# A change to a kernel

A Trainium2 kernel in raw Bass. Each change is traced through the code before it is run; then its result is given, and at the end why.

## The inputs

From the reference program:

~~~python
D_MODEL = 1024
BATCH = 1
SEQ = 256
DEPTH = 2
GRID_W = 64
CTX_LEN = 256
EPS = 1e-6
ROPE_BASE = 10000.0
QBLOCK = 128
N_MOD = 6
MLA_HEADS = 4
MLA_Q_RANK = 256
MLA_KV_RANK = 128
MLA_NOPE = 64
MLA_ROPE = 32
MLA_V = 64
MLA_SCALE = (MLA_NOPE + MLA_ROPE) ** -0.5
SWA_HEADS = 4
SWA_KV_HEADS = 2
SWA_HEAD_DIM = 64
SWA_WINDOW = 128
SWA_SCALE = SWA_HEAD_DIM ** -0.5
DIFF_HEADS = 4
DIFF_QK = 32
DIFF_V = 64
DIFF_SCALE = DIFF_QK ** -0.5
POOL_WINDOWS = (2, 4, 8, 16)
POOL_GROUP = 64
MIX_A = MLA_HEADS * MLA_V
MIX_B = SWA_HEADS * SWA_HEAD_DIM
MIX_C = DIFF_HEADS * DIFF_V
MIX_D = len(POOL_WINDOWS) * POOL_GROUP
D_MIX = MIX_A + MIX_B + MIX_C + MIX_D
IN_SIZES = (MLA_Q_RANK, MLA_KV_RANK, MLA_ROPE,
            SWA_HEADS * SWA_HEAD_DIM, SWA_KV_HEADS * SWA_HEAD_DIM, SWA_KV_HEADS * SWA_HEAD_DIM,
            2 * DIFF_HEADS * DIFF_QK, 2 * DIFF_HEADS * DIFF_QK, DIFF_HEADS * DIFF_V,
            MIX_D)
D_IN = sum(IN_SIZES)
N_EXPERT_GROUPS = 4
D_EXPERT = 512
def setup_inputs(seed: int = 0) -> dict:
    key = jax.random.key(seed)
    ks = jax.random.split(key, 24)
    f32 = jnp.float32
    def nrm(k, shape, scale):
        return jax.random.normal(k, shape, f32) * scale
    return {
        "x": nrm(ks[0], (BATCH, SEQ, D_MODEL), 1.0),
        "c": nrm(ks[1], (BATCH, D_MODEL), 1.0),
        "ctx": nrm(ks[2], (BATCH, CTX_LEN, D_MODEL), 1.0),
        "c_ctx": nrm(ks[3], (D_MODEL,), 1.0),
        "ada_w": nrm(ks[4], (DEPTH, D_MODEL, N_MOD * D_MODEL), 0.5 * D_MODEL ** -0.5),
        "ada_b": nrm(ks[5], (DEPTH, N_MOD * D_MODEL), 0.02),
        "norm_g": 1.0 + nrm(ks[6], (DEPTH, 4, D_MODEL), 0.05),
        "w_in": nrm(ks[7], (DEPTH, D_MODEL, D_IN), D_MODEL ** -0.5),
        "mla_q_gain": 1.0 + nrm(ks[8], (DEPTH, MLA_Q_RANK), 0.05),
        "mla_kv_gain": 1.0 + nrm(ks[9], (DEPTH, MLA_KV_RANK), 0.05),
        "mla_w_uq": nrm(ks[10], (DEPTH, MLA_Q_RANK, MLA_HEADS * (MLA_NOPE + MLA_ROPE)), MLA_Q_RANK ** -0.5),
        "mla_w_ukv": nrm(ks[11], (DEPTH, MLA_KV_RANK, MLA_HEADS * (MLA_NOPE + MLA_V)), MLA_KV_RANK ** -0.5),
        "swa_sink": nrm(ks[12], (DEPTH, SWA_HEADS), 0.5),
        "diff_lambda": nrm(ks[13], (DEPTH, 4, DIFF_QK), 0.1),
        "diff_subln": 1.0 + nrm(ks[14], (DEPTH, DIFF_V), 0.05),
        "pool_w": nrm(ks[15], (DEPTH, len(POOL_WINDOWS), POOL_GROUP, POOL_GROUP), POOL_GROUP ** -0.5),
        "pool_scale": 1.0 + nrm(ks[16], (DEPTH, MIX_D), 0.1),
        "w_out": nrm(ks[17], (DEPTH, D_MIX, D_MODEL), D_MIX ** -0.5),
        "router_gw": nrm(ks[18], (DEPTH, D_MODEL, N_EXPERT_GROUPS), D_MODEL ** -0.5),
        "router_gb": nrm(ks[19], (DEPTH, N_EXPERT_GROUPS), 0.01),
        "router_ew": nrm(ks[20], (DEPTH, D_MODEL, N_EXPERTS), D_MODEL ** -0.5),
        "router_eb": nrm(ks[21], (DEPTH, N_EXPERTS), 0.01),
        "exp_w_gu": nrm(ks[22], (DEPTH, N_EXPERTS, D_MODEL, 2 * D_EXPERT), D_MODEL ** -0.5),
        "exp_w_down": nrm(ks[23], (DEPTH, N_EXPERTS, D_EXPERT, D_MODEL), D_EXPERT ** -0.5),
    }
def setup_inputs(seed=0):
    import zlib
    import numpy as np
    out = dict(_drawn_inputs(seed))
    spreads = {}
    factors = {'mla_kv_gain': 8.0,
     'swa_sink': 64.0,
     'router_gb': 3.499,
     'diff_subln': 5.161,
     'router_eb': 5.585}
    for name, (base, spread) in spreads.items():
        noise = np.random.default_rng([zlib.crc32(name.encode()), seed]).standard_normal(out[name].shape)
        drawn = base * np.exp(spread * noise) if base else spread * noise
        out[name] = jnp.asarray(drawn.astype(out[name].dtype))
    for name, factor in factors.items():
        out[name] = (out[name] * factor).astype(out[name].dtype)
    return out
~~~

## The kernel

This version passes the check below. Parts that the changes do not touch are left out, as marked.

~~~python
import concourse.bass as bass
from concourse import mybir
from contextlib import ExitStack
import numpy as np
F32 = mybir.dt.float32
BF16 = mybir.dt.bfloat16
I32 = mybir.dt.int32
ALU = mybir.AluOpType
ACT = mybir.ActivationFunctionType
AX = mybir.AxisListType
ds = bass.ds
P = 128
D = 1024
KD = D // P
SEQ = 256
NTOK = 512
DEPTH = 2
GRID_W = 64
EPS = 1e-6
HEADS = 4
MLA_NOPE, MLA_ROPE, MLA_V = 64, 32, 64
MLA_QK = MLA_NOPE + MLA_ROPE
MLA_SCALE = MLA_QK ** -0.5
SWA_D, SWA_WINDOW = 64, 128
SWA_SCALE = SWA_D ** -0.5
DIFF_QK = 32
# ... lines 27 to 33 stand in the diff
C_CQ, C_CKV, C_KR, C_BQ, C_BK, C_BV, C_DQ, C_DK, C_DV, C_U, C_END = (
# ... lines 35 to 92 left out
    def sem(self, name):
        if name not in self.sems:
            self.sems[name] = self.ctx.enter_context(self.nc.semaphore(name))
        return self.sems[name]
    def mark(self, family, *keys, by=1):
        self.count[family] = self.count.get(family, 0) + by
        for key in keys:
            assert key not in self.where, key
            self.where[key] = (family, self.count[family])
        return self.sem(family), by
    def name(self, family, key):
        self.where[key] = (family, self.count[family])
    def at(self, *key):
        if self.known is None:
            return self.sem("unknown"), 1
        family, n = self.known.where[key]
        return self.sem(family), n
# ... lines 110 to 116 left out
def hybrid_block(nc, A, out, known=None):
    ctx = ExitStack()
    with ctx:
        M = Marks(nc, ctx, known)
        mark, at, sem = M.mark, M.at, M.sem
        def sb(name, shape, dt=F32):
            return ctx.enter_context(nc.sbuf_tensor(name, shape, dt))
# ... lines 124 to 136 stand in the diff
        rows = R1[:, :].rearrange("p (t d) -> p t d", t=4)
        oT = R1[:, :].rearrange("p (k t) -> p k t", k=KD)
        mixT = hT
# ... lines 140 to 174 stand in the diff
        pa = sb("pa", [P, 2, PADW])
# ... lines 176 to 185 left out
        w_pool = sb("w_pool", [P, 2, P])
# ... lines 187 to 211 left out
        spos = sb("spos", [P, 2, 4], I32)
# ... lines 213 to 221 stand in the diff
        RING, B_SUM, B_ADA = 6, 6, 7
        def C(name, rows_=P):
            a, b = CST[name]
            return cst[0:rows_, a:b]
        ident = C("ident")
# ... lines 227 to 234 left out
        def units(L):
            return [(kind, qt, h) for kind in KINDS for qt in range(q_tokens(L) // P) for h in range(HEADS)]
        TILES = {"cq0": (0, 0), "cq1": (P, 0), "ckv": (C_CKV, 1), "kr": (C_KR, 1), "bk": (C_BK - C_BQ, 1), "bq0": (0, 0),
# ... lines 238 to 250 stand in the diff
        for i in range(4):
# ... lines 252 to 254 left out
        n_stage0 = len(items)
        items += [("in", 1, i) for i in range(4)] + [("out", 1, i) for i in range(2)]
        item_no = {it: n for n, it in enumerate(items)}
        def stage_source(it):
            kind, L, i = it
            if kind == "ada":
                r, kk = i // 4, i % 4
                return A["ada_w"][L].rearrange("(p k) n -> p k n", k=KD)[:, 2 * kk:2 * kk + 2, r * 2048:(r + 1) * 2048]
            if kind == "in":
# ... lines 264 to 272 stand in the diff
            return b[:, 0:KD * n].rearrange("p (k n) -> p k n", k=KD)
# ... lines 274 to 277 left out
        def _(pe):
# ... lines 279 to 352 left out
            def rotate(S, L, name, x, kind, lo, hi):
# ... lines 354 to 356 left out
                nc.tensor.matmul(t[lo:hi, 0:SEQ], r[lo:hi, lo:hi], x, start=True, stop=True)\
                    .then_inc(*mark(S, ("filled", "rot", L, name)))
# ... lines 359 to 365 stand in the diff
                for h in range(HEADS):
                    t = take("qa", L, h)
# ... lines 368 to 377 left out
                for j in range(2):
                    t = take("va", L, j)
                    for i in range(2):
                        tt = 2 * j + i
                        mm = nc.tensor.matmul(t[:, i * 256:(i + 1) * 256], ckv[:, tt * P:(tt + 1) * P], wv,
# ... lines 383 to 389 stand in the diff
                U, nq = units(L), q_tokens(L)
                ada, done = ada_plan(L), 0
                def scores(u):
                    kind, qt, h = U[u]
                    nk = NTOK if qt < 2 else SEQ
                    keys, qs = slice(NTOK - nk, NTOK), slice(qt * P, (qt + 1) * P)
                    if kind == "mla":
                        if qt == 0:
                            pe.wait_ge(*at("roped", L, f"qa{h}"))
# ... lines 399 to 405 stand in the diff
                            pe.wait_ge(*at("roped", L, "bq1"))
# ... lines 407 to 415 stand in the diff
                        if qt == 0 and h == 0:
                            pe.wait_ge(*at("dq_split", L, 1))
                            pe.wait_ge(*at("roped", L, "dk1"))
# ... lines 419 to 425 stand in the diff
# ... lines 426 to 430 left out
                def values(u):
                    kind, qt, h = U[u]
                    n, k0 = (4, 0) if qt < 2 else (2, 2)
                    pe.wait_ge(*at("probT", L, u))
                    if qt == 0 and h == 0:
# ... lines 436 to 443 stand in the diff
# ... lines 444 to 466 left out
                if ada:
                    ada_turn(S, 1, 2)
# ... lines 469 to 475 stand in the diff
                S, nq = f"pe_out{L}", q_tokens(L)
                pe.wait_ge(*at("mixT", L))
                for m in range(KD):
                    it = ("out", L, m // 4)
# ... lines 480 to 512 left out
                        mm = nc.tensor.matmul(t[:, tt * 16:tt * 16 + 16], C("before") if i == tt else ones[:, :],
                                              r16[:, 2, i, :], start=(i == 0), stop=(i == last))
                mm.then_inc(*mark(S, ("filled", "rk", L)))
            def experts(L):
# ... lines 517 to 563 stand in the diff
# ... lines 564 to 609 left out
        def _(act):
# ... lines 611 to 644 left out
            def copy(S, dst, job, n=NTOK, lo=0, hi=P, scale=1.0, keys=()):
                src = read(act, *job)[lo:hi, 0:n]
                a(dst, src, ACT.Copy, scale=scale).then_inc(*mark(S, ("read", *job), *keys))
            def project(L):
# ... lines 649 to 651 left out
                for j in range(2):
                    act.wait_ge(*at("read", f"cq{j}", L))
# ... lines 654 to 671 stand in the diff
                        act.wait_ge(*at("pads"))
                    else:
                        act.wait_ge(*at("dg", L - 1, j))
                    src = read(act, f"u{j}", L)
                    ns = nq // SEQ
                    a(up[j][:, 0:ns, 16:16 + SEQ], src[:, 0:nq].rearrange("p (s t) -> p s t", s=ns), ACT.Copy)\
                        .then_inc(*mark(S, ("read", f"u{j}", L)))
# ... lines 679 to 689 stand in the diff
                U, nq = units(L), q_tokens(L)
# ... lines 691 to 760 left out
# ... lines 761 to 784 stand in the diff
                    act.wait_ge(*at("y_sum", L, tt))
                    if tt == 0:
                        act.wait_ge(*at("tab", L))
# ... lines 788 to 846 left out
        def _(v):
# ... lines 848 to 859 left out
            def ada_columns(S, L, r):
# ... lines 861 to 871 left out
                elif r == 1:
                    tt_(amp[L][:, 1, :, :], mod[L][:, 16:24, :], gains(1), ALU.mult).then_inc(*mark(S, ("amp", L, 1)))
                else:
                    tt_(amp[L][:, 3, :, :], mod[L][:, 40:48, :], gains(3), ALU.mult)
# ... lines 876 to 882 stand in the diff
                tt_(rope_s[i][lo:hi, :], t, C("sin_" + kind)[lo:hi, :], ALU.mult).then_inc(*mark(S, ("read", "rot", L, name)))
                v.wait_ge(*at("read", "rot", L, name))
                v.wait_ge(*at("x_cos", L, name))
                tt_(x, rope_c[i][lo:hi, :], rope_s[i][lo:hi, :], ALU.add).then_inc(*mark(S, ("roped", L, name)))
            def latents(L):
# ... lines 888 to 893 left out
                stt(ckv, ckv, vecT[:, 68 + L:69 + L], rstd[:, :], ALU.mult, ALU.mult).then_inc(*mark(S, ("ckvn", L)))
# ... lines 895 to 908 stand in the diff
                U, nq = units(L), q_tokens(L)
                per = len(U) // 3
                ada = ada_plan(L)
# ... lines 912 to 997 left out
            def route(L):
                S, nt = f"v_route{L}", q_tokens(L) // P
                n = [0]
                def step(ins, *keys):
                    n[0] += 1
                    ins.then_inc(*mark(S, ("step", L, n[0]), *keys))
                    v.wait_ge(*at("step", L, n[0]))
# ... lines 1005 to 1058 left out
                step(nc.vector.tensor_copy(tabs[L][:, T_TOTAL:T_TOTAL + 1], e16[:, 2, 15:16]), ("tab", L))
# ... lines 1060 to 1062 left out
                for which in range(2):
                    step(tt_(r16[:, 4, 0:nt, :], r16[:, 3, 0:nt, :], r16[:, which, 0:nt, :], ALU.mult))
                    step(red(s1(11 + which), r16[:, 4, 0:nt, :], AX.X, ALU.add))
                    step(nc.vector.tensor_copy(spos[:, which, 0:nt], s1(11 + which)))
# ... lines 1067 to 1087 stand in the diff
                for tt in range(nt):
                    v.wait_ge(*at("y_gathered", L, tt))
                    ts(ya[:, tt, :], ya[:, tt, :], rs[:, 9, tt:tt + 1], None, ALU.mult).then_inc(*mark(S, ("y1", L, tt)))
# ... lines 1091 to 1149 left out
        def _(g_):
            gt = nc.gpsimd.tensor_tensor
            def cosines(L):
# ... lines 1153 to 1159 stand in the diff
                    if n >= 2:
                        g_.wait_ge(*at("roped", L, order[n - 2]))
                    gt(rope_c[n % 2][lo:hi, :], x, C("cos_" + kind)[lo:hi, :], ALU.mult).then_inc(*mark(S, ("x_cos", L, name)))
            def pooling(L, j):
                S, ns = f"g_pool{L}", q_tokens(L) // SEQ
                n = [0]
                def step(ins, *keys):
                    n[0] += 1
                    ins.then_inc(*mark(S, ("pstep", L, j, n[0]), *keys))
                    g_.wait_ge(*at("pstep", L, j, n[0]))
# ... lines 1170 to 1177 left out
                else:
# ... lines 1179 to 1185 stand in the diff
                step(gt(d[:, 0:ns, :], d[:, 0:ns, :], up[j][:, 0:ns, 16:16 + SEQ], ALU.subtract), ("dg", L, j))
            def route(L):
# ... lines 1188 to 1191 left out
                for which in range(2):
                    g_.wait_ge(*at("slot", L, which))
                    for tt in range(nt):
                        g_.indirect_dma_start(slot_tab[L], bass.IndirectOffsetOnAxis(ap=spos_t[:, 2, which * 4 + tt:which * 4 + tt + 1], axis=0),
# ... lines 1196 to 1221 stand in the diff
                    for which, dst in ((0, ya), (1, yb)):
                        g_.indirect_dma_start(dst[:, tt, :], None, y_rows,
                                              bass.IndirectOffsetOnAxis(ap=spos[:, which, tt:tt + 1], axis=0))\
                            .then_inc(*mark(f"dma_y{L}{tt}", *([("y_gathered", L, tt)] if which else []), by=16))
            nc.gpsimd.memset(zero_tab[:, :], 0).then_inc(*mark("g_start", ("zero_tab",)))
            nc.gpsimd.memset(zeros[:, :], 0.0).then_inc(*mark("g_start", ("zeros",)))
# ... lines 1228 to 1234 stand in the diff
            for L in range(DEPTH):
# ... lines 1236 to 1247 left out
        @block.sync
# ... lines 1249 to 1266 stand in the diff
                lo, hi = (0, n_stage0) if L == 0 else (n_stage0, len(items))
                if L:
                    sp.wait_ge(sem(f"y_done{L - 1}"), total)
# ... lines 1270 to 1274 left out
                for n in (hi - 2, hi - 1):
                    sp.wait_ge(*at("used", n))
                expert(L, 1, 1)()
# ... lines 1278 to 1289 stand in the diff
                sp.dma_start(out[0, tt * P:(tt + 1) * P, :], rows[:, tt, :]).then_inc(*mark("dma_out", by=16))
            sp.wait_ge(sem("dma_out"), 32)
# ... lines 1292 to 1312 left out
~~~

## The check

Each version is built for the chip and then run in the instruction-level simulator with its race detector on. The run must end, and the outputs must be finite and agree with the reference within bounds. A version can fail by a data race, a semaphore race, a deadlock, NaN or inf, wrong values, a read of memory that it has not written, or a refusal by the build. The simulator fills memory that was never written with NaN and refuses most reads of bytes that still belong to an earlier tile.

## Change 1, to the kernel above

~~~diff
--- before.py
+++ after.py
@@ -27,7 +27,8 @@
 DIFF_SCALE = DIFF_QK ** -0.5
 N_EXP, N_GRP, PER_GRP, F_EXP = 16, 4, 4, 512
 BLK = 64
-MAXBLK = (2 * NTOK + N_EXP * (BLK - 1)) // BLK + 2
+MAXBLK = (2 * NTOK + N_EXP * (BLK - 1)) // BLK
+COLS = MAXBLK + 3
 LAM_INIT = [0.8 - 0.6 * float(np.exp(-0.3 * L)) for L in range(DEPTH)]
 NEG = -1e30
 LN_EXP = "natural_log_exp_and_others"
@@ -124,13 +125,14 @@
         def scratch(name, shape, dt=F32):
             return nc.dram_tensor(name, shape, dt, kind="Internal").ap()
         h_rows = [scratch(f"h_rows{L}", (NTOK if L == 0 else SEQ, D)) for L in range(DEPTH)]
-        slot_tab = [scratch(f"slot_tab{L}", (BLK * MAXBLK, 1), I32) for L in range(DEPTH)]
-        y_rows = scratch("y_rows", (BLK * (MAXBLK - 1), D))
-        W = [sb(f"weights{i}", [P, 12 * D]) for i in range(2)]
+        slot_tab = [scratch(f"slot_tab{L}", (BLK * COLS, 1), I32) for L in range(DEPTH)]
+        y_rows = scratch("y_rows", (BLK * (MAXBLK + 1), D))
+        EXP_W = 12 * D
+        W = [sb(f"weights{i}", [P, EXP_W]) for i in range(2)]
         w_gu = [W[i][:, 0:8 * D].rearrange("p (k c h n) -> p k h c n", k=KD, c=2, h=2) for i in range(2)]
         w_gu_in = [W[i][:, 0:8 * D].rearrange("p (k n) -> p k n", k=KD) for i in range(2)]
         w_dn = [W[i][:, 8 * D:12 * D].rearrange("p (k n) -> p k n", k=4) for i in range(2)]
-        stage = [W[1][:, i * 4 * D:(i + 1) * 4 * D] for i in range(3)]
+        stages = [[W[1 - L % 2][:, i * 4 * D:(i + 1) * 4 * D] for i in range(3)] for L in range(DEPTH)]
         xT = sb("xT", [P, KD, NTOK])
         hT = sb("hT", [P, KD, NTOK])
         R1 = sb("R1", [P, 4 * D])
@@ -140,35 +142,34 @@
         def part(region, lo, n, s=None, **kw):
             a = region[:, lo:lo + n]
             return a.rearrange(s, **kw) if s else a
-        A0 = W[0]
+        places = {}
         o = 0
-        qa = part(A0, o, 4 * NTOK, "p (h t) -> p h t", h=4); o += 4 * NTOK
-        ka = part(A0, o, 4 * NTOK, "p (h t) -> p h t", h=4); o += 4 * NTOK
-        bq = part(A0, o, 2 * NTOK, "p (h t) -> p h t", h=2); o += 2 * NTOK
-        bk = part(A0, o, NTOK); o += NTOK
-        dq = part(A0, o, 4 * NTOK, "p (j v t) -> p j v t", j=2, v=2); o += 4 * NTOK
-        dk = part(A0, o, 2 * NTOK, "p (h t) -> p h t", h=2); o += 2 * NTOK
-        va = part(A0, o, 4 * 256, "p (t c) -> p t c", t=4); o += 4 * 256
-        bv = part(A0, o, 4 * P, "p (t c) -> p t c", t=4); o += 4 * P
-        dv = part(A0, o, 4 * 256, "p (t c) -> p t c", t=4); o += 4 * 256
-        dg = part(A0, o, 2 * NTOK, "p (j t) -> p j t", j=2); o += 2 * NTOK
-        assert o <= 12 * D
+        for name, n, s, kw in (("qa", 4 * NTOK, "p (h t) -> p h t", dict(h=4)), ("ka", 4 * NTOK, "p (h t) -> p h t", dict(h=4)),
+                               ("bq", 2 * NTOK, "p (h t) -> p h t", dict(h=2)), ("bk", NTOK, None, {}),
+                               ("dq", 4 * NTOK, "p (j v t) -> p j v t", dict(j=2, v=2)),
+                               ("dk", 2 * NTOK, "p (h t) -> p h t", dict(h=2)), ("va", 4 * 256, "p (t c) -> p t c", dict(t=4)),
+                               ("bv", 4 * P, "p (t c) -> p t c", dict(t=4)), ("dv", 4 * 256, "p (t c) -> p t c", dict(t=4)),
+                               ("dg", 2 * NTOK, "p (j t) -> p j t", dict(j=2))):
+            places[name] = [part(W[L % 2], o, n, s, **kw) for L in range(DEPTH)]
+            o += n
+        assert o <= EXP_W
+        qas, kas, bqs, bks, dqs, dks, vas, bvs, dvs, dgs = places.values()
         prob = [part(R1, i * NTOK, NTOK) for i in range(4)]
         probT = [part(R1, (4 + i) * NTOK, NTOK, "p (k q) -> p k q", k=4) for i in range(2)]
         rope_c = [part(R1, 6 * NTOK + i * SEQ, SEQ) for i in range(2)]
         rope_s = [part(R1, 7 * NTOK + i * SEQ, SEQ) for i in range(2)]
-        xg = R1[0:BLK, 0:D]
-        xgT = part(R1, D, KD * BLK, "p (k s) -> p k s", k=KD)
-        silu_g = part(R1, D + 512, 256)
-        act_rows = part(R1, D + 768, 256)
-        actT = part(R1, 2 * D, 256, "p (c s) -> p c s", c=2)
-        y_sb = part(R1, 2 * D + 256, 512)
+        xg_in = [R1[0:BLK, i * D:(i + 1) * D] for i in range(2)]
+        xg = R1[0:BLK, 2 * D:3 * D]
+        xgT = part(R1, 3 * D, KD * BLK, "p (k s) -> p k s", k=KD)
         ya = hT[:, :, :].rearrange("p k t -> p (k t)").rearrange("p (t d) -> p t d", t=4)
         yb = rows
         lat = sb("lat", [P, 4 * NTOK])
         cq = part(lat, 0, 2 * NTOK, "p (j t) -> p j t", j=2)
         ckv = part(lat, 2 * NTOK, NTOK)
         kr = part(lat, 3 * NTOK, NTOK)
+        y_sb = [part(lat, i * 512, 512) for i in range(2)]
+        silu_g, act_rows = (part(lat, 1024 + i * 256, 256) for i in range(2))
+        actT = part(lat, 1536, 256, "p (c s) -> p c s", c=2)
         om = [part(lat, i * 4 * 256, 4 * 256, "p (q c) -> p q c", q=4) for i in range(2)]
         PADW = 288
         up = [sb(f"up{j}", [P, 2, PADW]) for j in range(2)]
@@ -213,9 +214,9 @@
         spos_t = sb("spos_t", [P, 3, 8], I32)
         zeros = sb("zeros", [P, D // 2])
         tok_id = sb("tok_id", [P, 4], I32)
-        zero_tab = sb("zero_tab", [BLK, MAXBLK], I32)
-        slots = sb("slots", [BLK, MAXBLK], I32)
-        slot_col = sb("slot_col", [BLK, 1], I32)
+        zero_tab = sb("zero_tab", [BLK, COLS], I32)
+        slots = sb("slots", [BLK, COLS], I32)
+        slot_col = sb("slot_col", [BLK, 2], I32)
         tabs = [sb(f"tab{L}", [P, 64], I32) for L in range(DEPTH)]
         T_NB, T_START, T_CUM, T_TOTAL = 0, 16, 32, 48
         psum = ctx.enter_context(nc.psum_tensor("psum", [P, 8, 512], F32))
@@ -238,13 +239,14 @@
                  "bq1": (0, 0), "dq0": (0, 0), "dq1": (P, 0), "dk0": (C_DK - C_DQ, 1), "dk1": (C_DK - C_DQ + P, 1),
                  "u0": (C_U - C_DV, 0), "u1": (C_U - C_DV + P, 0)}
         VALUES = {"bv": (P, range(4)), "dv0": (256, range(2)), "dv1": (256, range(2, 4))}
-        ROPES = {"kr": (kr[64:96, 0:SEQ], "mla", 64, 96), "bk": (bk[:, 0:SEQ], "swa", 0, P)}
-        for j in range(2):
-            ROPES[f"bq{j}"] = (bq[:, j, 0:SEQ], "swa", 0, P)
-            ROPES[f"dq{j}"] = (dq[:, j, 0, 0:SEQ], "diff", 0, P)
-            ROPES[f"dk{j}"] = (dk[:, j, 0:SEQ], "diff", 0, P)
-        for h in range(HEADS):
-            ROPES[f"qa{h}"] = (qa[0:MLA_QK, h, 0:SEQ], "mla", 0, MLA_QK)
+        ROPES = [{"kr": (kr[64:96, 0:SEQ], "mla", 64, 96), "bk": (bks[L][:, 0:SEQ], "swa", 0, P)} for L in range(DEPTH)]
+        for L in range(DEPTH):
+            for j in range(2):
+                ROPES[L][f"bq{j}"] = (bqs[L][:, j, 0:SEQ], "swa", 0, P)
+                ROPES[L][f"dq{j}"] = (dqs[L][:, j, 0, 0:SEQ], "diff", 0, P)
+                ROPES[L][f"dk{j}"] = (dks[L][:, j, 0:SEQ], "diff", 0, P)
+            for i in range(HEADS):
+                ROPES[L][f"qa{i}"] = (qas[L][0:MLA_QK, i, 0:SEQ], "mla", 0, MLA_QK)
         items = []
         for i in range(4):
             items.append(("ada", 0, i))
@@ -264,9 +266,11 @@
                 a, b = IN_CHUNKS[i]
                 return A["w_in"][L].rearrange("(k p) n -> p k n", p=P)[:, :, a:b]
             return A["w_out"][L].rearrange("(k p) n -> p k n", p=P)[:, :, i * 512:(i + 1) * 512]
+        def stage_buffer(n):
+            return stages[0][n % 3] if n < n_stage0 else stages[1][(n - n_stage0) % 3]
         def staged(it):
             kind, L, i = it
-            b = stage[item_no[it] % 3]
+            b = stage_buffer(item_no[it])
             if kind == "ada":
                 return b.rearrange("p (k g n) -> p k g n", k=2, g=4)
             n = IN_CHUNKS[i][1] - IN_CHUNKS[i][0] if kind == "in" else 512
@@ -359,7 +363,7 @@
             def latent_projections(L):
                 S, nq = f"pe_lat{L}", q_tokens(L)
                 for name in ("kr", "bk", "bq0", "bq1"):
-                    x, kind, lo, hi = ROPES[name]
+                    x, kind, lo, hi = ROPES[L][name]
                     rotate(S, L, name, x, kind, lo, hi)
                 pe.wait_ge(*at("small_w", L))
                 pe.wait_ge(*at("cqn", L))
@@ -383,7 +387,7 @@
                                               start=True, stop=True)
                     mm.then_inc(*mark(S, ("filled", "va", L, j)))
                 for name in ("qa0", "qa1", "qa2", "qa3", "dq0", "dk0", "dq1", "dk1"):
-                    x, kind, lo, hi = ROPES[name]
+                    x, kind, lo, hi = ROPES[L][name]
                     rotate(S, L, name, x, kind, lo, hi)
             def mix(L):
                 S = f"pe_mix{L}"
@@ -399,7 +403,7 @@
                             pe.wait_ge(*at("ka", L, h))
                             pe.wait_ge(*at("kr_out", L, h))
                         t = take("s", L, u, 0)
-                        nc.tensor.matmul(t[:, 0:nk], qa[0:MLA_QK, h, qs], ka[0:MLA_QK, h, keys], start=True, stop=True)\
+                        nc.tensor.matmul(t[:, 0:nk], qas[L][0:MLA_QK, h, qs], kas[L][0:MLA_QK, h, keys], start=True, stop=True)\
                             .then_inc(*mark(S, ("filled", "s", L, u, 0)))
                     elif kind == "swa":
                         if qt == 0 and h == 0:
@@ -407,9 +411,9 @@
                         t = take("s", L, u, 0)
                         lo, local = 64 * (h // 2), qt < 2
                         if local:
-                            nc.tensor.matmul(t[:, 0:SEQ], bq[lo:lo + 64, h % 2, qs], bk[lo:lo + 64, 0:SEQ], start=True, stop=False)
+                            nc.tensor.matmul(t[:, 0:SEQ], bqs[L][lo:lo + 64, h % 2, qs], bks[L][lo:lo + 64, 0:SEQ], start=True, stop=False)
                             nc.tensor.matmul(t[:, 0:SEQ], ident16[:, :], band[:, qt * SEQ:(qt + 1) * SEQ], start=False, stop=True)
-                        mm = nc.tensor.matmul(t[:, nk - SEQ:nk], bq[lo:lo + 64, h % 2, qs], bk[lo:lo + 64, SEQ:NTOK],
+                        mm = nc.tensor.matmul(t[:, nk - SEQ:nk], bqs[L][lo:lo + 64, h % 2, qs], bks[L][lo:lo + 64, SEQ:NTOK],
                                               start=True, stop=True)
                         mm.then_inc(*mark(S, ("filled", "s", L, u, 0)))
                     else:
@@ -419,7 +423,7 @@
                         j, lo = h // 2, 64 * (h % 2)
                         for v in range(2):
                             t = take("s", L, u, v)
-                            nc.tensor.matmul(t[:, 0:nk], dq[lo:lo + 64, j, v, qs], dk[lo:lo + 64, j, keys],
+                            nc.tensor.matmul(t[:, 0:nk], dqs[L][lo:lo + 64, j, v, qs], dks[L][lo:lo + 64, j, keys],
                                              start=True, stop=True).then_inc(*mark(S, ("filled", "s", L, u, v)))
                 def turn(u):
                     kind, qt, h = U[u]
@@ -436,8 +440,8 @@
                         pe.wait_ge(*at("v", L, kind))
                     t = take("o", L, u)
                     for i in range(n):
-                        v = {"mla": va[:, k0 + i, h * 64:h * 64 + 64], "diff": dv[:, k0 + i, h * 64:h * 64 + 64],
-                             "swa": bv[:, k0 + i, (h // 2) * 64:(h // 2) * 64 + 64]}[kind]
+                        v = {"mla": vas[L][:, k0 + i, h * 64:h * 64 + 64], "diff": dvs[L][:, k0 + i, h * 64:h * 64 + 64],
+                             "swa": bvs[L][:, k0 + i, (h // 2) * 64:(h // 2) * 64 + 64]}[kind]
                         mm = nc.tensor.matmul(t[:, 0:64], probT[u % 2][:, i, :], v, start=(i == 0), stop=(i == n - 1))
                     mm.then_inc(*mark(S, ("filled", "o", L, u)))
                 def merge(kind):
@@ -469,7 +473,7 @@
                 for j in range(2):
                     pe.wait_ge(*at("dg", L, j))
                     t = take("pool", L, j)
-                    nc.tensor.matmul(t[:, 0:nq], w_pool[:, j, :], dg[:, j, 0:nq], start=True, stop=True)\
+                    nc.tensor.matmul(t[:, 0:nq], w_pool[:, j, :], dgs[L][:, j, 0:nq], start=True, stop=True)\
                         .then_inc(*mark(S, ("filled", "pool", L, j)))
                 merge("diff")
             def project_out(L):
@@ -517,47 +521,64 @@
                 for job in M.order[-RING:]:
                     pe.wait_ge(*at("read", *job))
                 xt_ps, gu_ps, at_ps, y_ps = (psum[:, b, :] for b in range(4))
-                gathered, x_turned, x_ready = sem(f"gathered{L}"), sem(f"x_turned{L}"), sem(f"x_ready{L}")
+                x_rows, x_turned, x_ready = sem(f"x_rows{L}"), sem(f"x_turned{L}"), sem(f"x_ready{L}")
                 gu_done, act_ready = sem(f"gu_done{L}"), sem(f"act_ready{L}")
                 act_turned, actT_ready, y_done = sem(f"act_turned{L}"), sem(f"actT_ready{L}"), sem(f"y_done{L}")
-                def turn_x():
+                def turn_x(g):
+                    pe.wait_ge(x_rows, g + 1)
                     for k in range(KD):
                         mm = nc.tensor.transpose(xt_ps[:, k * BLK:(k + 1) * BLK], xg[:, k * P:(k + 1) * P], ident[0:BLK, 0:BLK])
                     mm.then_inc(x_turned, 1)
+                def gate_up(g, place):
+                    pe.wait_ge(x_ready, g + 1)
+                    for k in range(KD):
+                        for j in range(2):
+                            mm = nc.tensor.matmul(gu_ps[64 * j:64 * j + 64, :], xgT[:, k, :], w_gu[place][:, k, j, :, :],
+                                                  start=(k == 0), stop=(k == KD - 1), skip_group_check=True)
+                    mm.then_inc(gu_done, 1)
+                def turn_act(g):
+                    pe.wait_ge(act_ready, g + 1)
+                    for c in range(2):
+                        mm = nc.tensor.transpose(at_ps[:, c * P:(c + 1) * P], act_rows[:, c * P:(c + 1) * P], ident)
+                    mm.then_inc(act_turned, 1)
+                def down(g, place):
+                    pe.wait_ge(actT_ready, g + 1)
+                    for kk in range(4):
+                        for j in range(2):
+                            mm = nc.tensor.matmul(y_ps[64 * j:64 * j + 64, :],
+                                                  actT[:, kk % 2, (kk // 2) * 64:(kk // 2) * 64 + 64],
+                                                  w_dn[place][:, kk, j * 512:(j + 1) * 512],
+                                                  start=(kk == 0), stop=(kk == 3), skip_group_check=True)
+                    mm.then_inc(y_done, 1)
+                turn_x(0)
                 pe.wait_ge(*at("tab", L))
-                pe.wait_ge(gathered, 16)
-                turn_x()
                 with pe.Fori(0, N_EXP // 2) as pair:
                     for par in range(2):
-                        nb = pe.value_load(tabs[L][0:1, ds(pair * 2 + (T_NB + par), 1)], min_val=1, max_val=8)
-                        g0 = pe.value_load(tabs[L][0:1, ds(pair * 2 + (T_START + par), 1)], min_val=0, max_val=MAXBLK - 1)
-                        landed = (pair + (1 + L * (N_EXP // 2))) * 16
-                        for name in ("w_gu_lo", "w_gu_hi", "w_dn"):
-                            pe.wait_ge(sem(f"{name}{par}"), landed)
+                        place = (par + L) % 2
+                        n_blocks = pe.value_load(tabs[L][0:1, ds(pair * 2 + (T_NB + par), 1)], min_val=1, max_val=8)
+                        start = pe.value_load(tabs[L][0:1, ds(pair * 2 + (T_START + par), 1)], min_val=0, max_val=MAXBLK)
+                        pe.wait_ge(sem(f"w_gu{place}"), (pair + (L * (N_EXP // 2) + 1)) * 32)
                         pe.sem_inc(sem("pe_hold"), 1)
-                        with pe.Fori(0, nb) as b:
-                            g = g0 + b
-                            pe.wait_ge(x_ready, g + 1)
-                            for k in range(KD):
-                                for j in range(2):
-                                    mm = nc.tensor.matmul(gu_ps[64 * j:64 * j + 64, :], xgT[:, k, :], w_gu[par][:, k, j, :, :],
-                                                          start=(k == 0), stop=(k == KD - 1), skip_group_check=True)
-                            mm.then_inc(gu_done, 1)
-                            pe.wait_ge(gathered, (g + 2) * 16)
-                            pe.sem_inc(sem("pe_hold"), 1)
-                            turn_x()
-                            pe.wait_ge(act_ready, g + 1)
-                            for c in range(2):
-                                mm = nc.tensor.transpose(at_ps[:, c * P:(c + 1) * P], act_rows[:, c * P:(c + 1) * P], ident)
-                            mm.then_inc(act_turned, 1)
-                            pe.wait_ge(actT_ready, g + 1)
-                            for kk in range(4):
-                                for j in range(2):
-                                    mm = nc.tensor.matmul(y_ps[64 * j:64 * j + 64, :],
-                                                          actT[:, kk % 2, (kk // 2) * 64:(kk // 2) * 64 + 64],
-                                                          w_dn[par][:, kk, j * 512:(j + 1) * 512],
-                                                          start=(kk == 0), stop=(kk == 3), skip_group_check=True)
-                            mm.then_inc(y_done, 1)
+                        gate_up(start, place)
+                        turn_x(start + 1)
+                        if par:
+                            down(start - 1, 1 - place)
+                        else:
+                            with pe.If(pair > 0):
+                                down(start - 1, 1 - place)
+                        turn_act(start)
+                        pe.wait_ge(sem(f"w_dn{place}"), (pair + (L * (N_EXP // 2) + 1)) * 16)
+                        pe.sem_inc(sem("pe_hold"), 1)
+                        with pe.If(n_blocks > 1):
+                            with pe.Fori(start + 1, start + n_blocks) as g:
+                                gate_up(g, place)
+                                turn_x(g + 1)
+                                down(g - 1, place)
+                                turn_act(g)
+                total = pe.value_load(tabs[L][0:1, T_TOTAL:T_TOTAL + 1], min_val=N_EXP, max_val=MAXBLK)
+                down(total - 1, 1 - L % 2)
+                for s in (gu_done, x_turned, act_turned, y_done):
+                    pe.sem_inc(s, 1)
             def combine(L):
                 S, nt = f"pe_comb{L}", q_tokens(L) // P
                 pe.wait_ge(*at("banks_out", L))
@@ -654,18 +675,18 @@
                     square(S, ("cq", L), j, cq[:, j, 0:nq], nq, j)
                 copy(S, ckv, ("ckv", L))
                 copy(S, kr[64:96, :], ("kr", L), lo=64, hi=96, keys=[("tile", L, "kr")])
-                copy(S, bk, ("bk", L), keys=[("tile", L, "bk")])
+                copy(S, bks[L], ("bk", L), keys=[("tile", L, "bk")])
                 finish_rstd(S, ("cq", L), 1, nq, 256, ("xn", L, 1, KD - 1))
                 square(S, ("ckv", L), 0, ckv, NTOK, 0)
-                copy(S, bv[:, :, :].rearrange("p t c -> p (t c)"), ("bv", L), keys=[("v", L, "swa")])
+                copy(S, bvs[L][:, :, :].rearrange("p t c -> p (t c)"), ("bv", L), keys=[("v", L, "swa")])
                 for j in range(2):
-                    copy(S, bq[:, j, 0:nq], (f"bq{j}", L), nq, scale=SWA_SCALE, keys=[("tile", L, f"bq{j}")])
+                    copy(S, bqs[L][:, j, 0:nq], (f"bq{j}", L), nq, scale=SWA_SCALE, keys=[("tile", L, f"bq{j}")])
                 finish_rstd(S, ("ckv", L), 0, NTOK, 128, ("cqn", L))
                 for j in range(2):
-                    copy(S, dq[:, j, 0, 0:nq], (f"dq{j}", L), nq, scale=DIFF_SCALE, keys=[("tile", L, f"dq{j}")])
-                    copy(S, dk[:, j, :], (f"dk{j}", L), keys=[("tile", L, f"dk{j}")])
+                    copy(S, dqs[L][:, j, 0, 0:nq], (f"dq{j}", L), nq, scale=DIFF_SCALE, keys=[("tile", L, f"dq{j}")])
+                    copy(S, dks[L][:, j, :], (f"dk{j}", L), keys=[("tile", L, f"dk{j}")])
                 for j in range(2):
-                    copy(S, dv[:, 2 * j:2 * j + 2, :].rearrange("p t c -> p (t c)"), (f"dv{j}", L),
+                    copy(S, dvs[L][:, 2 * j:2 * j + 2, :].rearrange("p t c -> p (t c)"), (f"dv{j}", L),
                          keys=[("v", L, "diff")] if j else [])
                 for j in range(2):
                     if L == 0:
@@ -679,11 +700,11 @@
             def latent_projections(L):
                 S, nq = f"act_lat{L}", q_tokens(L)
                 for h in range(HEADS):
-                    copy(S, qa[0:MLA_QK, h, 0:nq], ("qa", L, h), nq, hi=MLA_QK, scale=MLA_SCALE, keys=[("tile", L, f"qa{h}")])
+                    copy(S, qas[L][0:MLA_QK, h, 0:nq], ("qa", L, h), nq, hi=MLA_QK, scale=MLA_SCALE, keys=[("tile", L, f"qa{h}")])
                 for h in range(HEADS):
-                    copy(S, ka[0:MLA_NOPE, h, :], ("ka", L, h), hi=MLA_NOPE, keys=[("ka", L, h)])
+                    copy(S, kas[L][0:MLA_NOPE, h, :], ("ka", L, h), hi=MLA_NOPE, keys=[("ka", L, h)])
                 for j in range(2):
-                    copy(S, va[:, 2 * j:2 * j + 2, :].rearrange("p t c -> p (t c)"), ("va", L, j),
+                    copy(S, vas[L][:, 2 * j:2 * j + 2, :].rearrange("p t c -> p (t c)"), ("va", L, j),
                          keys=[("v", L, "mla")] if j else [])
             def mix(L):
                 S = f"act_mix{L}"
@@ -761,24 +782,39 @@
             def experts(L):
                 gu_done, silu_ready = sem(f"gu_done{L}"), sem(f"silu_ready{L}")
                 act_turned, actT_ready, y_done = sem(f"act_turned{L}"), sem(f"actT_ready{L}"), sem(f"y_done{L}")
-                y_copied, y_stored = sem(f"y_copied{L}"), sem(f"y_stored{L}")
+                y_copied = sem(f"y_copied{L}")
+                def silu(g):
+                    act.wait_ge(gu_done, g + 1)
+                    a(silu_g, psum[:, 1, 0:256], ACT.Silu).then_inc(silu_ready, 1)
+                def actT_out(g):
+                    act.wait_ge(act_turned, g + 1)
+                    a(actT[:, :, :].rearrange("p c s -> p (c s)"), psum[:, 2, 0:256], ACT.Copy).then_inc(actT_ready, 1)
+                def y_out(n, par):
+                    act.wait_ge(y_done, n)
+                    act.wait_ge(sem(f"y_stored{par}{L}"), ((n + 1) >> 1) * 32)
+                    a(y_sb[par], psum[:, 3, :], ACT.Copy).then_inc(y_copied, 1)
+                    act.wait_ge(y_copied, n)
+                    for j in range(2):
+                        act.dma_start(y_rows[ds(n * BLK - BLK, BLK), j * 512:(j + 1) * 512], y_sb[par][64 * j:64 * j + 64, :])\
+                            .then_inc(sem(f"y_stored{par}{L}"), 16)
                 act.wait_ge(*at("tab", L))
                 act.wait_ge(*at("y_zero", 1))
-                act.sem_inc(y_stored, 32)
-                total = act.value_load(tabs[L][0:1, T_TOTAL:T_TOTAL + 1], min_val=N_EXP, max_val=MAXBLK - 1)
-                with act.Fori(0, total) as g:
-                    act.wait_ge(gu_done, g + 1)
-                    a(silu_g, psum[:, 1, 0:256], ACT.Silu).then_inc(silu_ready, 1)
-                    act.wait_ge(act_turned, g + 1)
-                    a(actT[:, :, :].rearrange("p c s -> p (c s)"), psum[:, 2, 0:256], ACT.Copy).then_inc(actT_ready, 1)
-                    act.wait_ge(y_done, g + 1)
-                    act.wait_ge(y_stored, (g + 1) * 32)
-                    a(y_sb, psum[:, 3, :], ACT.Copy).then_inc(y_copied, 1)
-                    act.wait_ge(y_copied, g + 1)
-                    for j in range(2):
-                        act.dma_start(y_rows[ds(g * BLK, BLK), j * 512:(j + 1) * 512], y_sb[64 * j:64 * j + 64, :])\
-                            .then_inc(y_stored, 16)
-                act.wait_ge(y_stored, total * 32 + 32)
+                for par in range(2):
+                    act.sem_inc(sem(f"y_stored{par}{L}"), 32)
+                total = act.value_load(tabs[L][0:1, T_TOTAL:T_TOTAL + 1], min_val=N_EXP, max_val=MAXBLK)
+                silu(0)
+                actT_out(0)
+                silu(1)
+                y_out(1, 0)
+                actT_out(1)
+                with act.Fori(1, (total + 1) >> 1) as pair:
+                    for par in range(2):
+                        g = pair * 2 + par
+                        silu(g)
+                        y_out(g, 1 - par)
+                        actT_out(g)
+                y_out(((total + 1) >> 1) * 2, 1)
+                act.sem_inc(sem("hold_act"), 1)
             def combine(L):
                 S, nt = f"act_comb{L}", q_tokens(L) // P
                 for tt in range(nt):
@@ -876,7 +912,7 @@
                     stt(amp[L][:, 2, :, :], mod[L][:, 32:40, :], 1.0, gains(2), ALU.add, ALU.mult).then_inc(*mark(S, ("amp", L, 2)))
             roped = []
             def rope(S, L, name):
-                x, kind, lo, hi = ROPES[name]
+                x, kind, lo, hi = ROPES[L][name]
                 i = len(roped) % 2
                 roped.append((L, name))
                 t = read(v, "rot", L, name)[lo:hi, 0:SEQ]
@@ -895,14 +931,14 @@
                 rope(S, L, "kr")
                 v.wait_ge(*at("roped", L, "kr"))
                 for h in range(HEADS):
-                    nc.vector.tensor_copy(ka[64:96, h, :], kr[64:96, :]).then_inc(*mark(S, ("kr_out", L, h)))
+                    nc.vector.tensor_copy(kas[L][64:96, h, :], kr[64:96, :]).then_inc(*mark(S, ("kr_out", L, h)))
                 for name in ("bk", "bq0", "bq1", "qa0", "qa1", "qa2", "qa3"):
                     rope(S, L, name)
                 for j in range(2):
                     rope(S, L, f"dq{j}")
                     v.wait_ge(*at("roped", L, f"dq{j}"))
-                    ts(dq[:, j, 1, 0:nq], dq[:, j, 0, 0:nq], C("parity")[:, 1:2], None, ALU.mult).then_inc(*mark(S, ("dq_odd", L, j)))
-                    ts(dq[:, j, 0, 0:nq], dq[:, j, 0, 0:nq], C("parity")[:, 0:1], None, ALU.mult).then_inc(*mark(S, ("dq_split", L, j)))
+                    ts(dqs[L][:, j, 1, 0:nq], dqs[L][:, j, 0, 0:nq], C("parity")[:, 1:2], None, ALU.mult).then_inc(*mark(S, ("dq_odd", L, j)))
+                    ts(dqs[L][:, j, 0, 0:nq], dqs[L][:, j, 0, 0:nq], C("parity")[:, 0:1], None, ALU.mult).then_inc(*mark(S, ("dq_split", L, j)))
                     rope(S, L, f"dk{j}")
             def mix(L):
                 S = f"v_mix{L}"
@@ -1067,21 +1103,23 @@
                     q = spos_t[:, :, which * 4:which * 4 + nt]
                     ts(q[:, 0], spos[:, which, 0:nt], BLK - 1, None, ALU.bitwise_and)
                     step(ts(q[:, 1], spos[:, which, 0:nt], 6, None, ALU.logical_shift_right))
-                    step(stt(q[:, 2], q[:, 0], float(MAXBLK), q[:, 1], ALU.mult, ALU.add), ("slot", L, which))
+                    step(stt(q[:, 2], q[:, 0], float(COLS), q[:, 1], ALU.mult, ALU.add), ("slot", L, which))
             def experts(L):
                 x_turned, x_ready = sem(f"x_turned{L}"), sem(f"x_ready{L}")
                 silu_ready, act_ready = sem(f"silu_ready{L}"), sem(f"act_ready{L}")
                 def x_out():
                     return nc.vector.tensor_copy(xgT[:, :, :].rearrange("p k s -> p (k s)"), psum[:, 0, :]).then_inc(x_ready, 1)
-                total = v.value_load(tabs[L][0:1, T_TOTAL:T_TOTAL + 1], min_val=N_EXP, max_val=MAXBLK - 1)
+                total = v.value_load(tabs[L][0:1, T_TOTAL:T_TOTAL + 1], min_val=N_EXP, max_val=MAXBLK)
                 v.wait_ge(x_turned, 1)
                 x_out()
-                with v.Fori(0, total) as g:
-                    v.wait_ge(silu_ready, g + 1)
-                    tt_(act_rows, silu_g, psum[:, 1, 256:512], ALU.mult).then_inc(act_ready, 1)
-                    v.wait_ge(x_turned, g + 2)
-                    x_out()
-                v.wait_ge(x_ready, total + 1)
+                with v.Fori(0, (total + 1) >> 1) as pair:
+                    for par in range(2):
+                        g = pair * 2 + par
+                        v.wait_ge(silu_ready, g + 1)
+                        tt_(act_rows, silu_g, psum[:, 1, 256:512], ALU.mult).then_inc(act_ready, 1)
+                        v.wait_ge(x_turned, g + 2)
+                        x_out()
+                v.wait_ge(x_ready, ((total + 1) >> 1) * 2 + 1)
                 nc.vector.memset(rs[:, 31, 0:1], 0.0).then_inc(*mark(f"v_comb{L}", ("banks_out", L)))
             def combine(L):
                 S, nt = f"v_comb{L}", q_tokens(L) // P
@@ -1153,7 +1191,7 @@
                 S = f"g_rope{L}"
                 order = ["kr", "bk", "bq0", "bq1", "qa0", "qa1", "qa2", "qa3", "dq0", "dk0", "dq1", "dk1"]
                 for n, name in enumerate(order):
-                    x, kind, lo, hi = ROPES[name]
+                    x, kind, lo, hi = ROPES[L][name]
                     g_.wait_ge(*at("tile", L, name))
                     if n:
                         g_.wait_ge(*at("x_cos", L, order[n - 1]))
@@ -1179,7 +1217,7 @@
                     widen(pb, pa, 2, PADW - 2, 1)
                     widen(pa, pb, 4, PADW - 4, 2)
                     widen(pb, pa, 8, PADW - 8, 4, 64)
-                d = dg[:, j, :].rearrange("p (s t) -> p s t", s=2)
+                d = dgs[L][:, j, :].rearrange("p (s t) -> p s t", s=2)
                 for r, src in ((0, pa), (64, pb)):
                     for s in range(ns):
                         step(gt(d[r:r + 64, s, :], src[r:r + 64, s, 16:16 + SEQ], inv_count[r:r + 64, j, :], ALU.mult))
@@ -1196,26 +1234,39 @@
                                               tok_id[:, tt:tt + 1], None)\
                             .then_inc(*mark(f"dma_slot{L}", ("slots_out", L, which, tt), by=16))
                 g_.wait_ge(*at("slots_out", L, 1, nt - 1))
-                g_.dma_start(slots[:, :], slot_tab[L].rearrange("(s b) o -> s (b o)", b=MAXBLK)).then_inc(*mark(f"dma_slots{L}", ("slots", L), by=16))
+                g_.dma_start(slots[:, :], slot_tab[L].rearrange("(s b) o -> s (b o)", b=COLS)).then_inc(*mark(f"dma_slots{L}", ("slots", L), by=16))
             def experts(L):
-                gathered, x_turned, col_ready = sem(f"gathered{L}"), sem(f"x_turned{L}"), sem(f"col_ready{L}")
+                x_rows, x_turned, col_ready = sem(f"x_rows{L}"), sem(f"x_turned{L}"), sem(f"col_ready{L}")
                 g_.wait_ge(*at("slots", L))
                 g_.wait_ge(*at("h_stored", L, q_tokens(L) // P - 1))
-                nc.gpsimd.tensor_copy(slot_col[:, :], slots[:, 0:1]).then_inc(col_ready, 1)
-                g_.wait_ge(col_ready, 1)
-                def gather():
-                    g_.indirect_dma_start(xg, None, h_rows[L], bass.IndirectOffsetOnAxis(ap=slot_col[:, 0:1], axis=0))\
-                        .then_inc(gathered, 16)
-                gather()
-                g_.wait_ge(*at("tab", L))
-                total = g_.value_load(tabs[L][0:1, T_TOTAL:T_TOTAL + 1], min_val=N_EXP, max_val=MAXBLK - 1)
-                with g_.Fori(1, total + 1) as g:
-                    g_.wait_ge(x_turned, g)
-                    nc.gpsimd.tensor_copy(slot_col[:, :], slots[:, ds(g, 1)]).then_inc(col_ready, 1)
+                def gather(g, par):
+                    nc.gpsimd.tensor_copy(slot_col[:, par:par + 1], slots[:, ds(g, 1)]).then_inc(col_ready, 1)
                     g_.wait_ge(col_ready, g + 1)
                     g_.sem_inc(sem("hold"), 1)
-                    gather()
-                g_.wait_ge(sem(f"y_stored{L}"), total * 32 + 32)
+                    g_.indirect_dma_start(xg_in[par], None, h_rows[L], bass.IndirectOffsetOnAxis(ap=slot_col[:, par:par + 1], axis=0))\
+                        .then_inc(sem(f"gathered{par}{L}"), 16)
+                def pass_on(g, par):
+                    g_.wait_ge(sem(f"gathered{par}{L}"), ((g >> 1) + 1) * 16)
+                    if not isinstance(g, int) or g:
+                        g_.wait_ge(x_turned, g)
+                    nc.gpsimd.tensor_copy(xg, xg_in[par]).then_inc(x_rows, 1)
+                    g_.wait_ge(x_rows, g + 1)
+                for par in range(2):
+                    gather(par, par)
+                g_.wait_ge(*at("tab", L))
+                total = g_.value_load(tabs[L][0:1, T_TOTAL:T_TOTAL + 1], min_val=N_EXP, max_val=MAXBLK)
+                pairs = (total >> 1) + 1
+                for par in range(2):
+                    pass_on(par, par)
+                    gather(par + 2, par)
+                with g_.Fori(1, pairs - 1) as pair:
+                    for par in range(2):
+                        pass_on(pair * 2 + par, par)
+                        gather(pair * 2 + (par + 2), par)
+                pass_on(pairs * 2 - 2, 0)
+                pass_on(pairs * 2 - 1, 1)
+                for par in range(2):
+                    g_.wait_ge(sem(f"y_stored{par}{L}"), ((total + 1) >> 1) * 32 + 32)
                 g_.sem_inc(sem("hold"), 1)
                 g_.wait_ge(*at("banks_out", L))
                 for tt in range(q_tokens(L) // P):
@@ -1228,7 +1279,7 @@
             nc.gpsimd.iota(tok_id[:, :], [[P, 4]], base=0, channel_multiplier=1).then_inc(*mark("g_start", ("tok_id",)))
             g_.wait_ge(*at("zero_tab"))
             for L in range(DEPTH):
-                g_.dma_start(slot_tab[L].rearrange("(s b) o -> s (b o)", b=MAXBLK), zero_tab[:, :])\
+                g_.dma_start(slot_tab[L].rearrange("(s b) o -> s (b o)", b=COLS), zero_tab[:, :])\
                     .then_inc(*mark("dma_zero", ("slots_zero", L), by=16))
             g_.wait_ge(*at("tok_id"))
             g_.wait_ge(*at("const"))
@@ -1249,18 +1300,19 @@
         def _(sp):
             def load(n):
                 it = items[n]
-                if n >= 3 and not (n >= n_stage0 and n - 3 < n_stage0):
+                if n >= (3 if n < n_stage0 else n_stage0 + 3):
                     sp.wait_ge(*at("used", n - 3))
-                sp.dma_start(staged(it) if it[0] != "ada" else stage[n % 3].rearrange("p (k c) -> p k c", k=2), stage_source(it))\
+                sp.dma_start(staged(it) if it[0] != "ada" else stage_buffer(n).rearrange("p (k c) -> p k c", k=2), stage_source(it))\
                     .then_inc(*mark(f"dma_stage{n % 3}", ("staged", n), by=16))
             def expert(L, e, par):
                 gu = A["exp_w_gu"][L].rearrange("e (k p) n -> e p k n", p=P)
                 dn = A["exp_w_down"][L].rearrange("e (k p) n -> e p k n", p=P)
                 def pick(x):
                     return x[e] if isinstance(e, int) else x[ds(e, 1), :, :, :].squeeze(0)
-                for i, name in enumerate(("w_gu_lo", "w_gu_hi")):
-                    sp.dma_start(w_gu_in[par][:, 4 * i:4 * i + 4, :], pick(gu)[:, 4 * i:4 * i + 4, :]).then_inc(sem(f"{name}{par}"), 16)
-                return lambda: sp.dma_start(w_dn[par], pick(dn)).then_inc(sem(f"w_dn{par}"), 16)
+                place = (par + L) % 2
+                for i in range(2):
+                    sp.dma_start(w_gu_in[place][:, 4 * i:4 * i + 4, :], pick(gu)[:, 4 * i:4 * i + 4, :]).then_inc(sem(f"w_gu{place}"), 16)
+                return lambda: sp.dma_start(w_dn[place], pick(dn)).then_inc(sem(f"w_dn{place}"), 16)
             sp.dma_start(rows[:, 0:2, :], A["x"][0].rearrange("(t p) d -> p t d", p=P)).then_inc(*mark("dma_x", by=16))
             sp.dma_start(rows[:, 2:4, :], A["ctx"][0].rearrange("(t p) d -> p t d", p=P)).then_inc(*mark("dma_x", ("x_rows",), by=16))
             for L in range(DEPTH):
@@ -1278,12 +1330,12 @@
                 sp.wait_ge(*at("tab", L))
                 with sp.Fori(1, N_EXP // 2) as pair:
                     for par in range(2):
-                        cum = sp.value_load(tabs[L][0:1, ds(pair * 2 + (T_CUM - 2 + par), 1)], min_val=1, max_val=MAXBLK - 1)
+                        cum = sp.value_load(tabs[L][0:1, ds(pair * 2 + (T_CUM - 2 + par), 1)], min_val=1, max_val=MAXBLK)
                         sp.wait_ge(sem(f"gu_done{L}"), cum)
                         down = expert(L, pair * 2 + par, par)
                         sp.wait_ge(sem(f"y_done{L}"), cum)
                         down()
-                total = sp.value_load(tabs[L][0:1, T_TOTAL:T_TOTAL + 1], min_val=N_EXP, max_val=MAXBLK - 1)
+                total = sp.value_load(tabs[L][0:1, T_TOTAL:T_TOTAL + 1], min_val=N_EXP, max_val=MAXBLK)
             for tt in range(2):
                 for half in range(2):
                     sp.wait_ge(*at("read", "fin", tt, half))
~~~

### Trace

1. Hunks in order.
- Constants: MAXBLK 33 → 31, COLS = 34.
- DRAM: `slot_tab` has BLK*COLS rows and `y_rows` has 32 blocks. `stages` is per layer, in `W[1 - L % 2]`.
- R1/lat: attention tensors per layer in `W[L % 2]`. `xg_in` ×2, `xg` and `xgT` in R1; `y_sb` ×2, `silu_g`, `act_rows` and `actT` in `lat`.
- `zero_tab` and `slots` get 34 columns, `slot_col` two.
- ROPES per layer, and `stage_buffer(n)`.
- PE projections and mix: renamed operands.
- PE experts: `down` is delayed by one block; `w_gu{place}` replaces lo/hi; four `sem_inc` at the end.
- ACT projections: renames. ACT experts: paired loop, `y_out` delayed, `y_stored{par}{L}`.
- Vector: renames, COLS, paired loop.
- Pool: renames, two gathers in flight, `pass_on` copies into `xg`.
- SP: `load`, `place`, bounds.

2. Is MAXBLK 31 enough? 1024 + 16·63 = 2032, and 2032 // 64 = 31. With k empty experts at one block each, the total is at most k + 16 + floor(63(16−k)/64) = 31 for k < 16. The old `y_rows` had 33−1 = 32 blocks and so has the new one. Scratch rows of an odd total land in block `total`, at most block 31, which is inside. Bounds hold.

3. Names. `places.values()` yields qa, ka, bq, bk, dq, dk, va, bv, dv, dg, the order of the unpacking. Offsets sum to 2048+2048+1024+512+2048+1024+1024+512+1024+1024 = 12288 = EXP_W, so the assert passes. Every printed use is indexed by L.

4. R1 and lat layouts. R1: `xg_in` 0–2047, `xg` 2048–3071, `xgT` 3072–3583, of 4096. lat: `y_sb` 0–1023, `silu_g` 1024, `act_rows` 1280, `actT` 1536–1791, of 2048. Nothing overlaps inside the phase. Could the gathers overwrite rows still being stored? Pool waits `h_stored` of the last tile before any gather, and `xg` and `xgT` follow the gathers. The h-row stores themselves are left out.

5. Weight halves. Layer 0: attention W[0], stages W[1], expert 0 in place 0. Layer 1: attention W[1], stages W[0], expert 0 in place 1. Expert 0 always replaces attention and expert 1 the stages, as the waits on `used` of `hi - 2` and `hi - 1` require. Layer 1's first stage loads write W[0] after `y_done0 >= total`; the last expert of layer 0, number 15, sits in W[1], so its final `down` is not even a reader there. `load` for n < n_stage0 + 3 skips `used` only for these fresh buffers.

6. Weight semaphores. Each expert adds 2·16 to `w_gu{place}`. PE waits `(pair + 8L + 1) * 32`: 32 first, 256 at layer 0's pair 7, 288 at layer 1's pair 0. The next load on a place follows `gu_done >= cum`, so it cannot fill an earlier wait. `w_dn` counts 16 the same way. The next `w_dn` load waits `y_done >= cum`, the delayed `down` included.

7. First trips on PE.
- turn_x(0), gate_up(0), turn_x(1), no `down`, turn_act(0), then the `w_dn` wait.
- If expert 0 has one block: gate_up(1), turn_x(2), down(0), turn_act(1).
- turn_x(1) needs `x_rows` 2; Pool's pass_on(1) needs `x_turned` 1, already made.
- turn_x(2) needs pass_on(2), with `x_turned` 2.
- ACT runs silu(0), actT_out(0), silu(1), y_out(1), actT_out(1); y_out(1) needs down(0), which needs only `actT_ready` 1.

No cycle appears.

8. Middle trip g, buffer by buffer.
- Bank 0: turn_x(g+1) follows gate_up(g), whose wait `x_ready >= g+1` proves Vector read it.
- Bank 1: gate_up(g) follows turn_act(g−1), which waited `act_ready` g, after both readers.
- Bank 2: turn_act(g) follows down(g−1), which waited `actT_ready` g.
- Bank 3: down(g−1) waits actT_out(g−1), issued after y_out(g−1) waited `y_copied`.
- `actT`: actT_out(g) follows y_out(g), which waited `y_done` g.
- `xgT`: x_out after silu_ready g+1, hence gate_up(g) is done.
- `act_rows`: silu(g) follows actT_out(g−1), which waited `act_turned` g.

Each pair has its wait.

9. Pool. gather(g+2) reuses `xg_in[par]` and `slot_col` after pass_on(g) waited the gathered count and its own `x_rows`. Per-parity count: g = 5 waits (2+1)·16 = 48 on parity 1, the third gather there. The Trainium skill's DMA page asks for one semaphore per in-flight slot, and this parity split gives it. Largest column: total 31 gives pairs 16, so columns reach 31 < 34. Unused columns hold token 0 from `zero_tab`.

10. Ends. Total 30: pairs 16; pass_on(31) waits `x_turned` 31, made by turn_x(30). Vector trips are g = 0..29, the last waiting 31; final `x_ready` 31. Total 31: pass_on(31) waits 31; Vector and ACT run a spare g = 31, fed by PE's increments: `gu_done` 32, `x_turned` 33, `act_turned` 32, `y_done` 32. The spare reads finite old PSUM and writes block 31, which no token's position names. Final `x_ready` is 33 = 16·2+1. `y_stored` per parity is 32 + 16·32 in both cases, what Pool waits.

11. y_out parity: n = 1 → 0, n = 2 → 1, n = 3 → 0. n = 3 waits 64, the preset 32 plus one store pair. The parity-0 buffer is thus free before it is rewritten.

12. Could the final `pe.sem_inc(y_done)` stand in for the last `down`? gu_done, x_turned and act_turned are safe: down(total−1) waited `actT_ready` total, and that chain proves their real increments landed. For `y_done`, no wait follows down(total−1). The Trainium skill's PSUM page says a sequencer increment after a matmul can fire while the matmul is in flight. If `sem_inc` is such an instruction, y_out(total), waiting `y_done >= total`, could be met early. The printed code does not show how `sem_inc` is issued; if it is issued in PE order behind the matmul, the count stands.

13. After the experts: banks_out precedes ACT's last reads of banks 2 and 3, but y gathering waits for all `y_stored`, which follow those copies. What PE's combine waits on besides banks_out is left out.

14. Weighing: buffers, counts and both parities of total close on printed waits. The riskiest access is bank 3's last read, guarded by `act.wait_ge(y_done, n)`, with step 12 as the open doubt and a semaphore race as its likeliest form. The forecast leans to a pass.

Verdict before the run: it passes the check (chance of passing: 60 in 100).

### Result

The version failed with a semaphore race.

~~~text
SemaphoreRace: SP (I-6968) waits for semaphore $136 y_done0 >= 23, which can be met by PE (I-1758) (incremented it to 22), PE (I-1838) (incremented it to 23) and also by PE (I-1758) (incremented it to 22), PE (I-1842) (incremented it to 24): on hardware the wait may pass after either.
~~~

## Trying a fix

Step 12 found it: with `total` 23, `down(22)` likely is I-1838 (`y_done0` to 23) and the closing `pe.sem_inc` I-1842 (24). SP's layer-1 stage wait for 23 may count either. PE must wait for `total` before its extra increments, in both layers.

~~~diff
--- before.py
+++ after.py
@@ -578,4 +578,5 @@
                 total = pe.value_load(tabs[L][0:1, T_TOTAL:T_TOTAL + 1], min_val=N_EXP, max_val=MAXBLK)
                 down(total - 1, 1 - L % 2)
+                pe.wait_ge(y_done, total)
                 for s in (gu_done, x_turned, act_turned, y_done):
                     pe.sem_inc(s, 1)
~~~

Every extra increment now comes after the last matmul's own increment, so neither SP's wait for `total` nor ACT's `y_out(total)` can count the spare one instead. No cycle opens: `down(total - 1)` has already passed `actT_ready` and needs none of the four increments. The remaining risk is a fault of layer 1 or of the left-out combine that the early stop hid; a pass is the likelier outcome. Chance of passing: 76 in 100.

The patched version failed with a data race.

~~~text
RaceCondition: Single-core race (core 0)
WRITE(R1) without proper synchronization with prior op WRITE(R1) which is DVE instruction #488, but this WRITE is only synchronized with DVE instructions through #487.
Prior Instruction I-5575 : DVE TensorCopy wait:S[x_turned0]>=R[DVE_tmp_5572] out=[dt.float32@R1_set+3072:[[4096, 128], [1, 512]]] in=[dt.float32@psum_set:[[4096, 128], [1, 512]]]  update:S[x_ready0]++1
Current Instruction I-5581 : DVE TensorCopy wait:S[x_turned0]>=R[DVE_tmp_5578] out=[dt.float32@R1_set+3072:[[4096, 128], [1, 512]]] in=[dt.float32@psum_set:[[4096, 128], [1, 512]]]  update:S[x_ready0]++1
~~~

### A second try, on top of the first

The `y_done0` race no longer shows; the run now stops at another fault of the spare trip. Both writers, I-5575 and I-5581, are Vector's `x_out()` into `xgT` (R1 from 3072). Normally `gate_up(g)` waits `x_ready >= g + 1` before it makes `gu_done`, so the next `x_out()` comes after the previous one has landed. With `total` 23, trip 22 writes `xgT` and makes `x_ready` 24, yet no `gate_up(23)` waits for it: the `pe.sem_inc` loop feeds spare trip 23 by itself. That loop and the rounded-up `v.Fori` of the change set this off. PE must wait `x_ready >= total + 1` before the loop; that restores the missing link at its source, whereas a wait in Vector's loop would repeat on every trip.

~~~diff
--- before.py
+++ after.py
@@ -579,4 +579,5 @@
                 down(total - 1, 1 - L % 2)
                 pe.wait_ge(y_done, total)
+                pe.wait_ge(x_ready, total + 1)
                 for s in (gu_done, x_turned, act_turned, y_done):
                     pe.sem_inc(s, 1)
~~~

For `total` 23 the wait needs `x_ready` 24, made by trip 22; for an even `total` the last real trip makes `total + 1`. Neither needs a spare increment, so no deadlock follows. The spare `x_out()` then comes after its predecessor through `gu_done`, `silu` and `silu_ready`. The spare writes of `act_rows`, `silu_g`, `actT` and `y_sb` already have ordering waits. Layer 1 and the left-out combine remain the risk, and a pass is likelier. Chance of passing: 75 in 100.

The patched version passed the check.

The run confirms that with both waits both races are gone and the check passes; it was not run on a chip. The total of layer 1 is not shown, so an even total may not have been exercised. Taking I-1838 for `down(22)` was a guess, marked likely; that this race went with the first wait bears it out. The patch cures both faults. It gives up letting the spare trip start before the last `down` ends, and keeps the rest of the change.

## Why change 1 failed

An increment that a wait does not count is safe when it is ordered after that wait or after the increments the wait counted. The closing `pe.sem_inc` on `y_done` had neither order behind the last `down`. The Trainium skill's PSUM page says why queue order is not enough: the sequencer waits for earlier instructions to be dispatched, not completed. Before the change only the matmuls into `y_ps` raised `y_done`.

The second rule: the check asks that two Vector writes to the same bytes be ordered by a wait, a chain of waits or an explicit drain, even with no reader between. Before, Vector's loop ran exactly `total` trips, so the gate-up matmuls of a real block stood between any two `x_out()`. Here both copies take the same bank 0, which no `turn_x` writes between them, and no `gate_up` reads the second copy. By the printed lines this second fault should not change a result on a chip; the wait on `x_ready` supplies the order that the check asks for.

SP's early pass would be mild: layer 1 stages load into `W[0]`, while the last `down` of layer 0 reads `W[1]`. A chip could still be harmed (not run): ACT's `y_out(23, 0)` waits on the same count, so it could read `psum[:, 3, :]` while PE writes that bank, a collision which that page says raises an error and returns wrong data.

The trace in hindsight. Step 12 found the place, "no wait follows down(total−1)", and then left it open with "If `sem_inc` is such an instruction". The same PSUM page lists semaphore operations among the sequencer-only instructions, so the doubt was already settled against the code. The other branch of step 12, "if it is issued in PE order behind the matmul, the count stands", is false: PE order alone does not make a sequencer increment wait for the matmul to complete. Step 14's claim that buffers and counts "close on printed waits" is false for `xgT` and for `y_done`, and it then leaned to a pass.

Step 12 also weighed only ACT's waiter. Step 5 had quoted SP's `y_done0 >= total` and argued only that the last `down` does not read `W[0]`, without recounting the wait against the extra increment.

Step 10 followed the spare trip's counts, its PSUM reads and its output block, but not its write of `xgT`. Step 8's reason there, "hence gate_up(g) is done", fails for the spare g, which has no `gate_up`.

Step 10's `y_stored` figure is also wrong for total 30: `(total + 1) >> 1` is then 15, so each parity ends at 32 + 15·32, which is still what Pool waits for.

In step 12, "that chain proves" is true for `x_turned` but leaves a link unsaid: it holds because matmuls complete in program order and `turn_x(total)` precedes the last `turn_act`.

To carry over. When an increment is added to a semaphore that other instructions also raise, recount every wait on that semaphore on every engine. For each wait that does not count the new increment, check that the increment is ordered after that wait or after the increments that it counts; a place behind a matmul in the queue does not give this order to a bare increment. When such increments feed a spare loop trip, check also each write of that trip for the ordering that the missing real work used to give.
